# A change to a kernel

A Trainium2 kernel in Tile. Each change is traced through the code before it is run; then its result is given, and at the end why.

## The inputs

From the reference program:

~~~python
D_MODEL = 2048
BATCH = 1
SEQ = 256
DEPTH = 1
CHUNK = 64
Q_BLOCK = 128
ATT_HEADS = 4
ATT_HEAD_DIM = 128
ATT_V_DIM = 2 * ATT_HEAD_DIM
ATT_WIDTH = ATT_HEADS * ATT_V_DIM
ROPE_THETA = 10000.0
CONV_CH = D_MODEL - ATT_WIDTH
CONV_WIDTH = 31
QK_COLS = ATT_HEADS * 2 * ATT_HEAD_DIM
IN_COLS = 2 * QK_COLS + ATT_WIDTH + 2 * CONV_CH
MIX_WIDTH = ATT_WIDTH + CONV_CH
FFN_HIDDEN = int(math.ceil(8 * D_MODEL / 3 / 256) * 256)
EPS = 1e-6
LN_EPS = 1e-5
kernel_name = "hybrid_diffattn_conformerconv_block"
_drawn_inputs = setup_inputs
def setup_inputs(seed: int = 0) -> dict:
    key = jax.random.key(seed)
    ks = jax.random.split(key, 20)
    f32 = jnp.float32
    L = DEPTH
    d = ATT_HEAD_DIM
    nrm = lambda k, shape, s: jax.random.normal(k, shape, f32) * s
    return {
        "x": jax.random.normal(ks[0], (BATCH, SEQ, D_MODEL), f32),
        "norm1_g": 1.0 + nrm(ks[1], (L, D_MODEL), 0.02),
        "w_in": nrm(ks[2], (L, D_MODEL, IN_COLS), D_MODEL ** -0.5),
        "q_norm_g": 1.0 + nrm(ks[3], (L, d), 0.02),
        "k_norm_g": 1.0 + nrm(ks[4], (L, d), 0.02),
        "lambda_q1": nrm(ks[5], (L, d), 0.1),
        "lambda_k1": nrm(ks[6], (L, d), 0.1),
        "lambda_q2": nrm(ks[7], (L, d), 0.1),
        "lambda_k2": nrm(ks[8], (L, d), 0.1),
        "subln_g": 1.0 + nrm(ks[9], (L, ATT_V_DIM), 0.02),
        "conv_w": nrm(ks[10], (L, CONV_WIDTH, 1, CONV_CH), CONV_WIDTH ** -0.5),
        "conv_b": nrm(ks[11], (L, CONV_CH), 0.02),
        "conv_ln_g": 1.0 + nrm(ks[12], (L, CONV_CH), 0.02),
        "conv_ln_b": nrm(ks[13], (L, CONV_CH), 0.02),
        "w_out": nrm(ks[14], (L, MIX_WIDTH, D_MODEL), MIX_WIDTH ** -0.5),
        "norm2_g": 1.0 + nrm(ks[15], (L, D_MODEL), 0.02),
        "w_gate": nrm(ks[16], (L, D_MODEL, FFN_HIDDEN), D_MODEL ** -0.5),
        "w_up": nrm(ks[17], (L, D_MODEL, FFN_HIDDEN), D_MODEL ** -0.5),
        "w_down": nrm(ks[18], (L, FFN_HIDDEN, D_MODEL), FFN_HIDDEN ** -0.5),
    }
def setup_inputs(seed=0):
    import zlib
    import numpy as np
    out = dict(_drawn_inputs(seed))
    spreads = {}
    factors = {'norm1_g': 2.857,
     'q_norm_g': 5.88,
     'k_norm_g': 5.66,
     'lambda_k2': 3.823,
     'subln_g': 5.333,
     'conv_b': 3.369,
     'conv_ln_g': 6.362,
     'conv_ln_b': 7.004,
     'norm2_g': 4.373}
    for name, (base, spread) in spreads.items():
        noise = np.random.default_rng([zlib.crc32(name.encode()), seed]).standard_normal(out[name].shape)
        drawn = base * np.exp(spread * noise) if base else spread * noise
        out[name] = __import__('jax').numpy.asarray(drawn.astype(out[name].dtype))
    for name, factor in factors.items():
        out[name] = (out[name] * factor).astype(out[name].dtype)
    return out
~~~

## The kernel

This version passes the check below.

~~~python
import math
from collections import deque
from contextlib import ExitStack
import numpy as np
import concourse.bass as bass
import concourse.tile as tile
from concourse import mybir
from concourse.masks import make_identity
from concourse._compat import with_exitstack
F32 = mybir.dt.float32
F32R = mybir.dt.float32r
AF = mybir.ActivationFunctionType
ALU = mybir.AluOpType
AX = mybir.AxisListType
P = 128
D = 2048
S = 256
NM = S // P
CHUNK = 64
H = 4
DH = 128
E = 2 * DH
CC = 1024
NCT = CC // P
W = 31
FF = 5632
KD = D // P
N = 512
EPS = 1e-6
LN_EPS = 1e-5
LAMBDA_INIT = 0.8 - 0.6 * math.exp(0.0)
THETA = 10000.0
MASKED = -3.0e38
ROWS = (("norm1_g", "g1", KD), ("norm2_g", "g2", KD), ("subln_g", "sg", 2),
        ("conv_b", "cb", NCT), ("conv_ln_g", "lg", NCT), ("conv_ln_b", "lb", NCT))
VECS = ("q_norm_g", "k_norm_g", "lambda_q1", "lambda_k1", "lambda_q2", "lambda_k2")
NR = sum(n for _, _, n in ROWS)
AT = {key: sum(n for _, _, n in ROWS[:i]) for i, (_, key, _) in enumerate(ROWS)}
NK = 2
WARM = 14
DEBUG = 1
AHEAD = 3
RAW_BUFS = 5
AUX = 4
HL_BUFS = 4
KTILE_US = 1.29
TAP_US = 0.396
LO_US = 0.568
FGROUPS = (6, 5)
def rope_constants():
    inv = np.float32(THETA) ** (-np.arange(0, DH, 2, dtype=np.float32) / np.float32(DH))
    ang = np.arange(S, dtype=np.float32)[:, None] * inv[None, :].astype(np.float32)
    c, s = np.cos(ang), np.sin(ang)
    return np.ascontiguousarray(
        np.stack([np.concatenate([c, c], -1), np.concatenate([-s, s], -1)], 1).astype(np.float32)
    )
@with_exitstack
def tile_block(
    ctx: ExitStack,
    tc: tile.TileContext,
    x, w_in, conv_w, w_out, w_gate, w_up, w_down, gains, vecs, rope, out,
):
    nc = tc.nc
    PSUM = bass.MemoryType.PSUM
    act, dve, pool, pe, sp = nc.scalar, nc.vector, nc.gpsimd, nc.tensor, nc.sync
    const = ctx.enter_context(tc.tile_pool(name="const", bufs=1))
    lhs = ctx.enter_context(tc.tile_pool(name="lhs", bufs=KD))
    wp = ctx.enter_context(tc.tile_pool(name="wp", bufs=4))
    small = ctx.enter_context(tc.tile_pool(name="small", bufs=4))
    prestack = ExitStack()
    pre = prestack.enter_context(tc.tile_pool(name="pre", bufs=2))
    acc_ps = ctx.enter_context(tc.tile_pool(name="acc", bufs=4, space=PSUM))
    aux_ps = ctx.enter_context(tc.tile_pool(name="aux", bufs=AUX, space=PSUM))
    h = [const.tile([P, D], F32, tag=f"h{m}", name=f"h{m}") for m in range(NM)]
    ident = const.tile([P, P], F32, tag="ident", name="ident")
    make_identity(nc, ident)
    neghalf = const.tile([P, 8], F32, tag="neghalf", name="neghalf")
    pool.memset(neghalf, -0.5)
    warm = aux_ps.tile([P, N], F32, tag="aux", name="ps_warm")
    for _ in range(WARM):
        pe.transpose(warm[:, :P], ident, ident)
    rows = const.tile([NR, P], F32, tag="rows", name="rows")
    act.dma_start(out=rows, in_=gains)
    act.copy(small.tile([P, 8], F32, tag="rsq", name="first"), neghalf)
    cols = const.tile([P, NR], F32, tag="cols", name="cols")
    def gain_columns():
        ps = aux_ps.tile([P, N], F32, tag="aux", name="ps_cols")
        pe.transpose(ps[:, :NR], rows, ident[:NR, :NR])
        act.copy(cols, ps[:, :NR])
    def col(key, k):
        return cols[:, AT[key] + k : AT[key] + k + 1]
    cw = const.tile([P, NCT, W], F32, tag="cw", name="cw")
    gcs = {}
    neg_lam = const.tile([P, 1], F32, tag="neg_lam", name="neg_lam")
    cw_rows = [pre.tile([W, N], F32, tag="va", name="cw_rows") for _ in range(CC // N)]
    rt = pre.tile([P, NM, 2, DH], F32, tag="vb", name="rt")
    gb = pre.tile([P, 2, DH], F32, tag="p1", name="gb")
    lamv = pre.tile([P, 4, DH], F32, tag="vc", name="lamv")
    for i in range(CC // N):
        pool.dma_start(out=cw_rows[i], in_=conv_w.rearrange("o w i c -> (o w i) c")[:, i * N : (i + 1) * N])
    for t, v in ((gb, vecs[:2]), (lamv, vecs[2:])):
        pool.dma_start(out=t, in_=v.rearrange("(o v) d -> o v d", o=1).to_broadcast(list(t.shape)))
    pool.dma_start(out=rt, in_=rope.rearrange("(m p) c d -> p m c d", p=P))
    def late_constants():
        pw = aux_ps.tile([P, N], F32, tag="aux", name="ps_cw")
        for ct in range(NCT):
            pe.transpose(pw[:, ct * W : (ct + 1) * W], cw_rows[ct * P // N][:, ct * P % N : ct * P % N + P], ident[:W, :W])
        act.copy(cw.rearrange("p c w -> p (c w)"), pw[:, : NCT * W])
        yield
        pool.tensor_scalar(cols[:, AT["sg"] : AT["sg"] + 2], cols[:, AT["sg"] : AT["sg"] + 2],
                           1.0 - LAMBDA_INIT, 0.0, ALU.mult, ALU.add)
        pool.tensor_scalar(gb[:, 0, :], gb[:, 0, :], 1.0 / math.sqrt(DH), 0.0, ALU.mult, ALU.add)
        hd = DH // 2
        for i, key in enumerate("qk"):
            for m in range(NM):
                t = const.tile([P, 2, DH], F32, tag=f"gcs{key}{m}", name=f"gcs{key}{m}")
                pool.tensor_tensor(t[:, 0, :], rt[:, m, 0, :], gb[:, i, :], ALU.mult)
                pool.tensor_tensor(t[:, 1, :hd], rt[:, m, 1, :hd], gb[:, i, hd:], ALU.mult)
                pool.tensor_tensor(t[:, 1, hd:], rt[:, m, 1, hd:], gb[:, i, :hd], ALU.mult)
                gcs[key, m] = t
        lp = pre.tile([P, 2, DH], F32, tag="att", name="lp")
        for i in range(2):
            pool.tensor_tensor(lp[:, i, :], lamv[:, 2 * i, :], lamv[:, 2 * i + 1, :], ALU.mult)
        for _ in range(4):
            yield
        ls = const.tile([P, 2], F32, tag="ls", name="ls")
        dve.tensor_reduce(ls, lp, AX.X, ALU.add)
        yield
        le = const.tile([P, 2], F32, tag="le", name="le")
        act.activation(le, ls, AF.Exp)
        pool.tensor_tensor(neg_lam, le[:, 1:2], le[:, 0:1], ALU.subtract)
        pool.tensor_scalar(neg_lam, neg_lam, 1.0, -LAMBDA_INIT, ALU.mult, ALU.add)
    def rsqrt_mean(dst, ss, n, eps):
        k = dst.shape[-1]
        t = small.tile([P, 8], F32, tag="rsq", name="rsq")
        pool.tensor_scalar(t[:, :k], ss, 1.0 / n, eps, ALU.mult, ALU.add)
        pool.tensor_tensor(dst, t[:, :k], neghalf[:, :k], ALU.pow)
    def lhs_pair(pfx, k):
        hi = lhs.tile([P, S], F32R, tag="lhi", name=f"{pfx}hi{k}")
        lo = lhs.tile([P, S], F32R, tag="llo", name=f"{pfx}lo{k}")
        return hi, lo
    def split_scaled(pair, src, scale):
        hi, lo = pair
        act.activation(hi, src, AF.Copy, scale=scale)
        dve.scalar_tensor_tensor(lo, src, scale, hi.bitcast(F32), ALU.mult, ALU.subtract)
    running = []
    def start(gen):
        running.append(gen)
    def resume():
        for g in list(running):
            if next(g, StopIteration) is StopIteration:
                running.remove(g)
    def lag(n):
        for _ in range(n):
            yield
    held = [0]
    def room(n, hold=0):
        while held[0] + n > AUX:
            yield
        held[0] += hold
    side = deque()
    credit = [0.0]
    def spend(us):
        credit[0] -= us
    def run_side():
        credit[0] = min(credit[0] + KTILE_US, KTILE_US)
        while side and credit[0] > 0:
            us, fn = side.popleft()
            spend(us)
            fn()
    chunks = []
    before = {}
    def block(w, c0, ks, xs, done=None, bkey=None, first=True, last=True):
        ks = list(ks)
        bkey = bkey if bkey is not None else ("b", len(chunks))
        for i in range(0, len(ks), NK):
            part = ks[i : i + NK]
            end = i + NK >= len(ks)
            chunks.append(dict(w=w, k0=part[0], nk=len(part), c0=c0, xs=xs, bkey=bkey,
                               first=first and i == 0, last=last and end, done=done if end else None))
    def split_chunk(fine, w, k0, nk, c0, **_):
        raw = wp.tile([P, NK, N], F32, tag="raw", name="raw", bufs=RAW_BUFS)
        parts = [(c0, N)] if isinstance(c0, int) else c0
        o = 0
        for c, n in parts:
            sp.dma_start(out=raw[:, :nk, o : o + n],
                         in_=w[k0 * P : (k0 + nk) * P, c : c + n].rearrange("(k p) n -> p k n", p=P))
            o += n
        hi = wp.tile([P, NK, N], F32R, tag="whi", name="whi", bufs=HL_BUFS)
        lo = wp.tile([P, NK, N], F32R, tag="wlo", name="wlo", bufs=HL_BUFS)
        step = 1 if fine else nk
        for j in range(0, nk, step):
            js = slice(j, j + step)
            act.copy(hi[:, js, :], raw[:, js, :])
            dve.tensor_tensor(lo[:, js, :], raw[:, js, :], hi[:, js, :].bitcast(F32), ALU.subtract)
        spend(LO_US * nk)
        return hi, lo
    def operand(xs, k):
        while (pair := xs(k)) is None:
            if DEBUG: print("late", k, len(side))
            while side:
                side.popleft()[1]()
            resume()
        return pair
    accs = {}
    def multiply(c, hi, lo):
        key = c["bkey"]
        if c["first"]:
            accs[key] = [acc_ps.tile([P, N], F32, tag="acc", name="acc") for _ in range(NM)]
        ps = accs[key]
        nk = c["nk"]
        for j in range(nk):
            xhi, xlo = operand(c["xs"], c["k0"] + j)
            for m in range(NM):
                ms = slice(m * P, (m + 1) * P)
                pe.matmul(ps[m], xhi[:, ms], hi[:, j, :], start=c["first"] and j == 0, stop=False)
                pe.matmul(ps[m], xlo[:, ms], hi[:, j, :], start=False, stop=False)
        resume()
        run_side()
        for m in range(NM):
            ms = slice(m * P, (m + 1) * P)
            for j in range(nk):
                xhi, _ = operand(c["xs"], c["k0"] + j)
                pe.matmul(ps[m], xhi[:, ms], lo[:, j, :], start=False, stop=c["last"] and j == nk - 1)
        resume()
        run_side()
        if c["done"]:
            start(c["done"](ps))
    def run_chunks():
        ready = deque()
        n = len(chunks)
        i = 0
        for t in range(n):
            while i < min(n, t + 1 + lead(t)):
                if i in before:
                    before[i]()
                ready.append(split_chunk(i < 2, **chunks[i]))
                i += 1
            multiply(chunks[t], *ready.popleft())
        while running:
            resume()
    xT = {}
    rstd1 = [const.tile([P, 1], F32, tag=f"rstd1_{m}", name=f"rstd1_{m}") for m in range(NM)]
    ss1 = [small.tile([P, KD // NK], F32, tag=f"ss1_{m}", name=f"ss1_{m}", bufs=1) for m in range(NM)]
    def square_sum(src, accum, **kw):
        junk = pre.tile([P, N], F32, tag="junk", name="junk", bufs=1)
        act.activation(junk[:, : src.shape[-1]], src, AF.Square, accum_out=accum, **kw)
    def x_load(c):
        cs = slice(c * NK * P, (c + 1) * NK * P)
        for m in range(NM):
            sp.dma_start(out=h[m][:, cs], in_=x[m * P : (m + 1) * P, cs])
    def x_chunk(c):
        for k in range(c * NK, (c + 1) * NK):
            ps = aux_ps.tile([P, N], F32, tag="aux", name="ps_x")
            for m in range(NM):
                pe.transpose(ps[:, m * P : (m + 1) * P], h[m][:, k * P : (k + 1) * P], ident)
            xT[k] = lhs_pair("x", k)
            split_scaled(xT[k], ps[:, :S], col("g1", k))
    def x_squares():
        for c in range(KD // NK):
            while len(xT) < (c + 1) * NK:
                yield
            for m in range(NM):
                square_sum(h[m][:, c * NK * P : (c + 1) * NK * P], ss1[m][:, c : c + 1])
            yield
        for m in range(NM):
            ss = small.tile([P, 1], F32, tag="ss1", name="ss1")
            dve.tensor_reduce(ss, ss1[m], AX.X, ALU.add)
            rsqrt_mean(rstd1[m], ss, D, EPS)
    NB = N // P
    HN = N // 2
    upad = [pre.tile([P, NB, S + W - 1], F32, tag=f"upad{b}", name=f"upad{b}", bufs=1) for b in range(CC // N)]
    for b in range(CC // N):
        pool.memset(upad[b][:, :, : W - 1], 0.0)
    y = pre.tile([P, NCT, S], F32, tag="y", name="y", bufs=1)
    def glu_done(b, ps):
        yield
        sig = []
        for m in range(NM):
            sig.append(pre.tile([P, HN], F32, tag="p1", name="sig"))
            act.activation(sig[m], ps[m][:, :HN], AF.Sigmoid, scale=rstd1[m])
        yield from lag(2)
        us = []
        for m in range(NM):
            u = pre.tile([P, HN], F32, tag="wt", name="u", bufs=4)
            dve.scalar_tensor_tensor(u, ps[m][:, HN:], rstd1[m], sig[m], ALU.mult, ALU.mult)
            us.append(u)
        spend(0.25)
        yield from lag(3)
        yield from room(1)
        pt = aux_ps.tile([P, 2, S], F32, tag="aux", name="ps_u")
        for j in range(2):
            for m in range(NM):
                pe.transpose(pt[:, j, m * P : (m + 1) * P], us[m][:, j * P : (j + 1) * P], ident)
        c0 = 2 * b
        act.copy(upad[c0 // NB][:, c0 % NB : c0 % NB + 2, W - 1 :], pt)
        yield
        for ct in (c0, c0 + 1):
            act.activation(y[:, ct, :], upad[ct // NB][:, ct % NB, :S], AF.Identity,
                           bias=col("cb", ct), scale=cw[:, ct, :1])
        for k in range(1, W):
            for ct in (c0, c0 + 1):
                side.append((TAP_US, lambda k=k, ct=ct: tap(k, ct)))
        if b % 2:
            side.append((0.0, lambda: start(conv_back(b // 2))))
    def tap(k, ct):
        src = upad[ct // NB][:, ct % NB, k : k + S]
        wk = cw[:, ct, k : k + 1]
        dve.scalar_tensor_tensor(y[:, ct, :], src, wk, y[:, ct, :], ALU.mult, ALU.add)
    ytok = {}
    stats = [small.tile([P, 2, dve.BN_STATS_DIM], F32, tag=f"stats{m}", name=f"stats{m}", bufs=1) for m in range(NM)]
    mixc = {}
    mixa = {}
    def conv_back(b):
        pts = []
        yield from room(2, 2)
        for m in range(NM):
            pt = aux_ps.tile([P, N], F32, tag="aux", name="ps_y")
            for i in range(NB):
                pe.transpose(pt[:, i * P : (i + 1) * P], y[:, b * NB + i, m * P : (m + 1) * P], ident)
            pts.append(pt)
        yield
        for m in range(NM):
            dve.bn_stats(stats[m][:, b, :], pts[m])
            yt = upad[b].rearrange("p c s -> p (c s)")[:, m * N : (m + 1) * N]
            act.copy(yt, pts[m])
            ytok[m, b] = yt
        held[0] -= 2
        spend(0.3)
        if b == 0:
            return
        yield
        lnr, lnb = [], []
        for m in range(NM):
            mv = small.tile([P, 2], F32, tag="mv", name="mv")
            dve.bn_aggr(mv, stats[m].rearrange("p a b -> p (a b)"))
            r = small.tile([P, 1], F32, tag="lnr", name="lnr")
            rsqrt_mean(r, mv[:, 1:2], 1.0, LN_EPS)
            nmr = small.tile([P, 1], F32, tag="lnb", name="lnb")
            pool.tensor_tensor(nmr, mv[:, 0:1], r, ALU.mult)
            pool.tensor_scalar(nmr, nmr, -1.0, 0.0, ALU.mult, ALU.add)
            lnr.append(r)
            lnb.append(nmr)
        yield
        yield
        for b in range(2):
            for m in range(NM):
                act.activation(ytok[m, b], ytok[m, b], AF.Identity, bias=lnb[m], scale=lnr[m])
            yield
        for b in range(2):
            for t in range(NB // 2):
                yield from room(1)
                pt = aux_ps.tile([P, 2, S], F32, tag="aux", name="ps_ln")
                for j in range(2):
                    i = 2 * t + j
                    for m in range(NM):
                        pe.transpose(pt[:, j, m * P : (m + 1) * P], ytok[m, b][:, i * P : (i + 1) * P], ident)
                for j in range(2):
                    ct = b * NB + 2 * t + j
                    z = pre.tile([P, S], F32, tag="z", name="z")
                    act.activation(z, pt[:, j, :], AF.Silu, bias=col("lb", ct), scale=col("lg", ct))
                    hi = pre.tile([P, S], F32R, tag="mchi", name=f"mchi{ct}", bufs=NCT)
                    lo = pre.tile([P, S], F32R, tag="mclo", name=f"mclo{ct}", bufs=NCT)
                    act.copy(hi, z)
                    dve.tensor_tensor(lo, z, hi.bitcast(F32), ALU.subtract)
                    mixc[ct] = (hi, lo)
                spend(0.7)
                yield
    v_sb = [pre.tile([P, H * E], F32, tag=f"v{m}", name=f"v{m}", bufs=1) for m in range(NM)]
    qkT = {key: pre.tile([P, 2 * H, S], F32, tag=f"{key}T", name=f"{key}T", bufs=1) for key in "qk"}
    def qk_done(key, b, ps):
        G = N // DH
        yield
        fs = []
        for m in range(NM):
            ss = small.tile([P, G], F32, tag="ssq", name="ssq")
            for j in range(G):
                square_sum(ps[m][:, j * DH : (j + 1) * DH], ss[:, j : j + 1], scale=rstd1[m])
            f = small.tile([P, G], F32, tag="fq", name="fq")
            rsqrt_mean(f, ss, DH, EPS)
            pool.tensor_scalar(f, f, rstd1[m], 0.0, ALU.mult, ALU.add)
            fs.append(f)
            yield from lag(2)
        for m in range(NM):
            qn = pre.tile([P, G, DH], F32, tag="va", name="qn")
            for j in range(G):
                act.activation(qn[:, j, :], ps[m][:, j * DH : (j + 1) * DH], AF.Copy, scale=fs[m][:, j : j + 1])
            yield from lag(2)
            t1 = pre.tile([P, G, DH], F32, tag="vb", name="t1")
            t2 = pre.tile([P, G, DH], F32, tag="vc", name="t2")
            tab = gcs[key, m]
            hd = DH // 2
            bc = lambda ap, n: ap.unsqueeze(1).to_broadcast([P, G, n])
            dve.tensor_tensor(t1, qn, bc(tab[:, 0, :], DH), ALU.mult)
            dve.tensor_tensor(t2[:, :, :hd], qn[:, :, hd:], bc(tab[:, 1, :hd], hd), ALU.mult)
            dve.tensor_tensor(t2[:, :, hd:], qn[:, :, :hd], bc(tab[:, 1, hd:], hd), ALU.mult)
            dve.tensor_tensor(t1, t1, t2, ALU.add)
            spend(1.65)
            yield from lag(4)
            yield from room(1)
            pt = aux_ps.tile([P, G, P], F32, tag="aux", name="ps_qk")
            for j in range(G):
                pe.transpose(pt[:, j, :], t1[:, j, :], ident)
            act.copy(qkT[key][:, b * G : (b + 1) * G, m * P : (m + 1) * P], pt)
        if key == "q":
            yield
            for hd in (2 * b, 2 * b + 1):
                start(attend_scores(hd))
                yield
                yield
    wTs = {}
    def attend_scores(hd):
        scs = []
        yield from room(2, 2)
        for m in range(NM):
            L = (m + 1) * P
            sc = aux_ps.tile([P, 2, S], F32, tag="aux", name="ps_s")
            for c in range(2):
                g = 2 * hd + c
                pe.matmul(sc[:, c, :L], qkT["q"][:, g, m * P : (m + 1) * P], qkT["k"][:, g, :L],
                          start=True, stop=True)
            scs.append(sc)
        yield from lag(2)
        nmxs, prs, sms = [], [], []
        for m in range(NM):
            L = (m + 1) * P
            sc = scs[m]
            dve.memset(sc[:CHUNK, :, L - CHUNK : L], MASKED)
            nmx = small.tile([P, 2], F32, tag="nmx", name="nmx")
            dve.tensor_reduce(nmx, sc[:, :, :L], AX.X, ALU.max, negate=True)
            nmxs.append(nmx)
        spend(0.1)
        yield from lag(3)
        for m in range(NM):
            L = (m + 1) * P
            pr = pre.tile([P, 2, S], F32, tag="pr", name="pr", bufs=4)
            sm = small.tile([P, 2], F32, tag="sm", name="sm")
            for c in range(2):
                act.activation(pr[:, c, :L], scs[m][:, c, :L], AF.Exp, bias=nmxs[m][:, c : c + 1],
                               accum_out=sm[:, c : c + 1])
            prs.append(pr)
            sms.append(sm)
        held[0] -= 2
        yield from lag(2)
        rs, a1s = [], []
        for m in range(NM):
            r = small.tile([P, 2], F32, tag="r", name="r")
            dve.reciprocal(r, sms[m])
            a1 = small.tile([P, 1], F32, tag="a1", name="a1")
            pool.tensor_tensor(a1, r[:, 1:2], neg_lam, ALU.mult)
            rs.append(r)
            a1s.append(a1)
        spend(0.3)
        yield from lag(2)
        p1s = []
        for m in range(NM):
            L = (m + 1) * P
            p1 = pre.tile([P, S], F32, tag="p1", name="p1")
            act.activation(p1[:, :L], prs[m][:, 1, :L], AF.Copy, scale=a1s[m])
            p1s.append(p1)
        yield from lag(2)
        wts = []
        for m in range(NM):
            L = (m + 1) * P
            wt = pre.tile([P, S], F32, tag="wt", name="wt", bufs=4)
            dve.scalar_tensor_tensor(wt[:, :L], prs[m][:, 0, :L], rs[m][:, 0:1], p1s[m][:, :L], ALU.mult, ALU.add)
            wts.append(wt)
        spend(0.4)
        yield from lag(4)
        yield from room(1)
        pt = aux_ps.tile([P, 3, P], F32, tag="aux", name="ps_wt")
        pe.transpose(pt[:, 0, :], wts[0][:, :P], ident)
        pe.transpose(pt[:, 1, :], wts[1][:, :P], ident)
        pe.transpose(pt[:, 2, :], wts[1][:, P:], ident)
        wT = qkT["q"][:, 2 * hd : 2 * hd + 2, :].rearrange("p g s -> p (g s)")[:, : 3 * P].rearrange("p (k s) -> p k s", k=3)
        act.copy(wT, pt)
        wTs[hd] = wT
    def v_done(b, ps):
        yield
        for m in range(NM):
            act.activation(v_sb[m][:, b * N : (b + 1) * N], ps[m], AF.Copy, scale=rstd1[m])
        yield
        for hd in (2 * b, 2 * b + 1):
            start(attend_values(hd))
            yield
    def attend_values(hd):
        while hd not in wTs:
            yield
        wT = wTs.pop(hd)
        rs, atts = [], []
        yield from room(1, 1)
        o = aux_ps.tile([P, NM, E], F32, tag="aux", name="ps_o")
        for m in range(NM):
            for k in range(m + 1):
                pe.matmul(o[:, m, :], wT[:, (0 if m == 0 else 1 + k), :], v_sb[k][:, hd * E : (hd + 1) * E],
                          start=k == 0, stop=k == m)
        yield
        for m in range(NM):
            ss = small.tile([P, 1], F32, tag="sso", name="sso")
            square_sum(o[:, m, :], ss)
            r = small.tile([P, 1], F32, tag="ro", name="ro")
            rsqrt_mean(r, ss, E, EPS)
            rs.append(r)
        yield
        yield
        for m in range(NM):
            at_ = pre.tile([P, E], F32, tag="att", name="att")
            act.activation(at_, o[:, m, :], AF.Copy, scale=rs[m])
            atts.append(at_)
        held[0] -= 1
        yield
        yield from room(1)
        pt = aux_ps.tile([P, 2, S], F32, tag="aux", name="ps_at")
        for e in range(2):
            for m in range(NM):
                pe.transpose(pt[:, e, m * P : (m + 1) * P], atts[m][:, e * P : (e + 1) * P], ident)
        for e in range(2):
            mixa[2 * hd + e] = lhs_pair("a", 2 * hd + e) if hd >= 2 else tuple(
                pre.tile([P, S], F32R, tag=t, name=t, bufs=4) for t in ("mahi", "malo"))
            split_scaled(mixa[2 * hd + e], pt[:, e, :], col("sg", e))
        spend(-0.9)
    hT = {}
    ss2 = [const.tile([P, 4], F32, tag=f"ss2_{m}", name=f"ss2_{m}") for m in range(NM)]
    rstd2 = [const.tile([P, 1], F32, tag=f"rstd2_{m}", name=f"rstd2_{m}") for m in range(NM)]
    def out_done(n, ps):
        cs = slice(n * N, (n + 1) * N)
        for m in range(NM):
            dve.tensor_tensor(h[m][:, cs], h[m][:, cs], ps[m], ALU.add)
        yield
        for t in range(N // P):
            k = n * (N // P) + t
            yield from room(1)
            pt = aux_ps.tile([P, N], F32, tag="aux", name="ps_h")
            for m in range(NM):
                pe.transpose(pt[:, m * P : (m + 1) * P], h[m][:, k * P : (k + 1) * P], ident)
            hT[k] = lhs_pair("h", k)
            split_scaled(hT[k], pt[:, :S], col("g2", k))
            if t % 2:
                yield
        for m in range(NM):
            square_sum(h[m][:, cs], ss2[m][:, n : n + 1])
        if n == D // N - 1:
            yield
            for m in range(NM):
                ss = small.tile([P, 1], F32, tag="ssh", name="ssh")
                dve.tensor_reduce(ss, ss2[m], AX.X, ALU.add)
                rsqrt_mean(rstd2[m], ss, D, EPS)
            yield
            yield
            prestack.close()
            ffn["pool"] = ctx.enter_context(tc.tile_pool(name="ffn", bufs=1))
    ffn = {}
    actT = {}
    sil = {}
    def silu_done(ps):
        yield
        for m in range(NM):
            sil[m] = ffn["pool"].tile([P, N], F32, tag="sil", name="sil", bufs=4)
            act.activation(sil[m], ps[m], AF.Silu, scale=rstd2[m])
    def up_done(j, ps):
        fp = ffn["pool"]
        yield
        aa = []
        for m in range(NM):
            a = fp.tile([P, N], F32, tag="a", name="a", bufs=4)
            dve.scalar_tensor_tensor(a, ps[m], rstd2[m], sil[m], ALU.mult, ALU.mult)
            aa.append(a)
        yield
        for t in range(N // P // 2):
            pt = aux_ps.tile([P, 2, S], F32, tag="aux", name="ps_a")
            for i in range(2):
                for m in range(NM):
                    c = (2 * t + i) * P
                    pe.transpose(pt[:, i, m * P : (m + 1) * P], aa[m][:, c : c + P], ident)
            hi = fp.tile([P, 2, S], F32R, tag="ahi", name="ahi", bufs=FGROUPS[0] * 2)
            lo = fp.tile([P, 2, S], F32R, tag="alo", name="alo", bufs=FGROUPS[0] * 2)
            act.copy(hi, pt)
            dve.tensor_tensor(lo, pt, hi.bitcast(F32), ALU.subtract)
            for i in range(2):
                actT[j * (N // P) + 2 * t + i] = (hi[:, i, :], lo[:, i, :])
            yield
    def down_done(g, n, ps):
        cs = slice(n * N, (n + 1) * N)
        for m in range(NM):
            dve.tensor_tensor(h[m][:, cs], h[m][:, cs], ps[m], ALU.add)
            if g == len(FGROUPS) - 1:
                sp.dma_start(out=out[m * P : (m + 1) * P, cs], in_=h[m][:, cs])
        yield
    QC, KC, VC, AC, GC = 0, 1024, 2048, 3072, 4096
    fx, fh, fa = xT.get, hT.get, actT.get
    fm = lambda k: mixa.get(k) if k < 8 else mixc.get(k - 8)
    for b in range(CC // HN):
        block(w_in, [(GC + b * HN, HN), (AC + b * HN, HN)], range(KD), fx, lambda ps, b=b: glu_done(b, ps))
    for b in range(2):
        block(w_in, KC + b * N, range(KD), fx, lambda ps, b=b: qk_done("k", b, ps))
        block(w_in, QC + b * N, range(KD), fx, lambda ps, b=b: qk_done("q", b, ps))
    for b in range(2):
        block(w_in, VC + b * N, range(KD), fx, lambda ps, b=b: v_done(b, ps))
    for ks, first, last in ((range(0, 4), True, False), (range(4, 8), False, False), (range(8, 16), False, True)):
        for n in range(2):
            block(w_out, n * N, ks, fm, (lambda ps, n=n: out_done(n, ps)) if last else None,
                  bkey=("o", n), first=first, last=last)
    for n in range(2, 4):
        block(w_out, n * N, range(16), fm, lambda ps, n=n: out_done(n, ps))
    j0 = 0
    for g, nb in enumerate(FGROUPS):
        for j in range(j0, j0 + nb):
            block(w_gate, j * N, range(KD), fh, silu_done)
            block(w_up, j * N, range(KD), fh, lambda ps, j=j: up_done(j, ps))
        for n in range(D // N):
            block(w_down, n * N, range(j0 * 4, (j0 + nb) * 4), fa, lambda ps, g=g, n=n: down_done(g, n, ps))
        j0 += nb
    XC = KD // NK
    lead = lambda t: 1 if t < XC else AHEAD
    def x_first(c):
        if c + 1 < XC:
            x_load(c + 1)
        x_chunk(c)
    for c in range(XC):
        before[c] = lambda c=c: x_first(c)
    before[0] = lambda: (x_load(0), gain_columns(), x_first(0))
    before[2] = lambda: (x_first(2), start(x_squares()))
    before[5] = lambda: (x_first(5), start(late_constants()))
    run_chunks()
_FLAT = {"x": (S, D), "w_in": (D, 5120), "conv_w": (1, W, 1, CC), "w_out": (D, D), "w_gate": (D, FF),
         "w_up": (D, FF), "w_down": (FF, D)}
def kernel(**inputs):
    import concourse.bacc as _bacc
    from concourse.bass_utils import run_bass_kernel_spmd as _run
    nc = _bacc.Bacc("TRN2", target_bir_lowering=False, num_devices=1)
    arrays, args = {}, []
    given = {name: np.asarray(inputs[name]).reshape(shape) for name, shape in _FLAT.items()}
    given["gains"] = np.concatenate([np.asarray(inputs[name]).reshape(n, P) for name, _, n in ROWS])
    given["vecs"] = np.concatenate([np.asarray(inputs[name]).reshape(1, DH) for name in VECS])
    given["rope"] = rope_constants()
    for name, a in given.items():
        a = np.ascontiguousarray(a)
        arrays[f"in_{name}_dram"] = a
        args.append(nc.dram_tensor(f"in_{name}_dram", a.shape, mybir.dt.from_np(a.dtype), kind="ExternalInput").ap())
    args.append(nc.dram_tensor("out_0_dram", (S, D), F32, kind="ExternalOutput").ap())
    with tile.TileContext(nc) as tc, tc.manual_schedule():
        tile_block(tc, *args)
    r = _run(nc, [arrays], core_ids=[0])
    return np.asarray(r.results[0]["out_0_dram"]).reshape(1, S, D)
~~~

## The check

Each version is built for the chip and then run in the instruction-level simulator with its race detector on. The run must end, and the outputs must be finite and agree with the reference within bounds. A version can fail by a data race, a semaphore race, a deadlock, NaN or inf, wrong values, a read of memory that it has not written, or a refusal by the build. The simulator fills memory that was never written with NaN and refuses most reads of bytes that still belong to an earlier tile. Tile gives a tile its slot at its first write; tiles of one tag take their slots in the order in which the code first writes them, while other ready work may be reordered; a deadlock over slots is found when the kernel is built. The race detector takes semaphore waits and drains, with what follows from them, as order. Queue order serves between TensorE's matmuls and transposes, except in the row-tile case below; on another engine it does not order a compute instruction's write after an earlier compute instruction's read, whatever the distance. It also counts as data races, when nothing orders them, two engines on one PSUM bank and 32-partition quadrant, reads included; two matmuls from different row tiles of one tiling mode into one bank and quadrant; and two Pool instructions in which different Q7 cores both read or both write the same 16 partitions, the cores being counted from each operand's start partition. A wait on an engine's compute instruction covers its earlier compute instructions. Most reads of SBUF or PSUM bytes last written under another tensor's name are refused, padding included.

## Change 1, to the kernel above

~~~diff
--- before.py
+++ after.py
@@ -170,14 +170,14 @@
             fn()
     chunks = []
     before = {}
-    def block(w, c0, ks, xs, done=None, bkey=None, first=True, last=True):
+    def block(w, c0, ks, xs, done=None, bkey=None, first=True, last=True, spare=False):
         ks = list(ks)
         bkey = bkey if bkey is not None else ("b", len(chunks))
         for i in range(0, len(ks), NK):
             part = ks[i : i + NK]
             end = i + NK >= len(ks)
             chunks.append(dict(w=w, k0=part[0], nk=len(part), c0=c0, xs=xs, bkey=bkey,
-                               first=first and i == 0, last=last and end, done=done if end else None))
+                               first=first and i == 0, last=last and end, done=done if end else None, spare=spare))
     def split_chunk(fine, w, k0, nk, c0, **_):
         raw = wp.tile([P, NK, N], F32, tag="raw", name="raw", bufs=RAW_BUFS)
         parts = [(c0, N)] if isinstance(c0, int) else c0
@@ -202,11 +202,20 @@
                 side.popleft()[1]()
             resume()
         return pair
+    now=[0]
+    def ev(*a):
+        print('EV',now[0],*a,'held',held[0],'side',len(side))
     accs = {}
     def multiply(c, hi, lo):
         key = c["bkey"]
         if c["first"]:
-            accs[key] = [acc_ps.tile([P, N], F32, tag="acc", name="acc") for _ in range(NM)]
+            if c["spare"]:
+                while held[0] + NM > AUX:
+                    resume()
+                held[0] += NM
+                accs[key] = [aux_ps.tile([P, N], F32, tag="aux", name="acc") for _ in range(NM)]
+            else:
+                accs[key] = [acc_ps.tile([P, N], F32, tag="acc", name="acc") for _ in range(NM)]
         ps = accs[key]
         nk = c["nk"]
         for j in range(nk):
@@ -236,6 +245,7 @@
                     before[i]()
                 ready.append(split_chunk(i < 2, **chunks[i]))
                 i += 1
+            now[0]=t
             multiply(chunks[t], *ready.popleft())
         while running:
             resume()
@@ -274,6 +284,7 @@
         pool.memset(upad[b][:, :, : W - 1], 0.0)
     y = pre.tile([P, NCT, S], F32, tag="y", name="y", bufs=1)
     def glu_done(b, ps):
+        ev('glu_done',b)
         yield
         sig = []
         for m in range(NM):
@@ -312,6 +323,7 @@
     mixc = {}
     mixa = {}
     def conv_back(b):
+        ev('conv_back',b)
         pts = []
         yield from room(2, 2)
         for m in range(NM):
@@ -364,53 +376,58 @@
                     act.copy(hi, z)
                     dve.tensor_tensor(lo, z, hi.bitcast(F32), ALU.subtract)
                     mixc[ct] = (hi, lo)
+                    ev('mixc',ct)
                 spend(0.7)
                 yield
     v_sb = [pre.tile([P, H * E], F32, tag=f"v{m}", name=f"v{m}", bufs=1) for m in range(NM)]
     qkT = {key: pre.tile([P, 2 * H, S], F32, tag=f"{key}T", name=f"{key}T", bufs=1) for key in "qk"}
     def qk_done(key, b, ps):
-        G = N // DH
-        yield
-        fs = []
-        for m in range(NM):
-            ss = small.tile([P, G], F32, tag="ssq", name="ssq")
-            for j in range(G):
-                square_sum(ps[m][:, j * DH : (j + 1) * DH], ss[:, j : j + 1], scale=rstd1[m])
-            f = small.tile([P, G], F32, tag="fq", name="fq")
-            rsqrt_mean(f, ss, DH, EPS)
-            pool.tensor_scalar(f, f, rstd1[m], 0.0, ALU.mult, ALU.add)
-            fs.append(f)
-            yield from lag(2)
-        for m in range(NM):
-            qn = pre.tile([P, G, DH], F32, tag="va", name="qn")
-            for j in range(G):
-                act.activation(qn[:, j, :], ps[m][:, j * DH : (j + 1) * DH], AF.Copy, scale=fs[m][:, j : j + 1])
-            yield from lag(2)
-            t1 = pre.tile([P, G, DH], F32, tag="vb", name="t1")
-            t2 = pre.tile([P, G, DH], F32, tag="vc", name="t2")
-            tab = gcs[key, m]
-            hd = DH // 2
-            bc = lambda ap, n: ap.unsqueeze(1).to_broadcast([P, G, n])
-            dve.tensor_tensor(t1, qn, bc(tab[:, 0, :], DH), ALU.mult)
-            dve.tensor_tensor(t2[:, :, :hd], qn[:, :, hd:], bc(tab[:, 1, :hd], hd), ALU.mult)
-            dve.tensor_tensor(t2[:, :, hd:], qn[:, :, :hd], bc(tab[:, 1, hd:], hd), ALU.mult)
-            dve.tensor_tensor(t1, t1, t2, ALU.add)
-            spend(1.65)
-            yield from lag(4)
-            yield from room(1)
-            pt = aux_ps.tile([P, G, P], F32, tag="aux", name="ps_qk")
-            for j in range(G):
-                pe.transpose(pt[:, j, :], t1[:, j, :], ident)
-            act.copy(qkT[key][:, b * G : (b + 1) * G, m * P : (m + 1) * P], pt)
+        ev('qk_done',key,b)
+        for m in range(NM):
+            yield
+            start(qk_rows(key, b, m, ps[m]))
+            yield
         if key == "q":
-            yield
             for hd in (2 * b, 2 * b + 1):
                 start(attend_scores(hd))
-                yield
-                yield
+                yield from lag(4)
+    placed = set()
+    def qk_rows(key, b, m, ps):
+        G = N // DH
+        ss = small.tile([P, G], F32, tag="ssq", name="ssq")
+        for j in range(G):
+            square_sum(ps[:, j * DH : (j + 1) * DH], ss[:, j : j + 1], scale=rstd1[m])
+        f = small.tile([P, G], F32, tag="fq", name="fq")
+        rsqrt_mean(f, ss, DH, EPS)
+        pool.tensor_scalar(f, f, rstd1[m], 0.0, ALU.mult, ALU.add)
+        yield from lag(2)
+        qn = pre.tile([P, G, DH], F32, tag="va", name="qn")
+        for j in range(G):
+            act.activation(qn[:, j, :], ps[:, j * DH : (j + 1) * DH], AF.Copy, scale=f[:, j : j + 1])
+        yield from lag(2)
+        t1 = pre.tile([P, G, DH], F32, tag="vb", name="t1")
+        t2 = pre.tile([P, G, DH], F32, tag="vc", name="t2")
+        tab = gcs[key, m]
+        hd = DH // 2
+        bc = lambda ap, n: ap.unsqueeze(1).to_broadcast([P, G, n])
+        dve.tensor_tensor(t1, qn, bc(tab[:, 0, :], DH), ALU.mult)
+        dve.tensor_tensor(t2[:, :, :hd], qn[:, :, hd:], bc(tab[:, 1, :hd], hd), ALU.mult)
+        dve.tensor_tensor(t2[:, :, hd:], qn[:, :, :hd], bc(tab[:, 1, hd:], hd), ALU.mult)
+        dve.tensor_tensor(t1, t1, t2, ALU.add)
+        spend(1.65)
+        yield from lag(4)
+        yield from room(1)
+        pt = aux_ps.tile([P, G, P], F32, tag="aux", name="ps_qk")
+        for j in range(G):
+            pe.transpose(pt[:, j, :], t1[:, j, :], ident)
+        act.copy(qkT[key][:, b * G : (b + 1) * G, m * P : (m + 1) * P], pt)
+        placed.add((key, b, m))
     wTs = {}
     def attend_scores(hd):
         scs = []
+        while not all((key, hd // 2, m) in placed for key in "qk" for m in range(NM)):
+            yield
+        yield
         yield from room(2, 2)
         for m in range(NM):
             L = (m + 1) * P
@@ -475,7 +492,9 @@
         wT = qkT["q"][:, 2 * hd : 2 * hd + 2, :].rearrange("p g s -> p (g s)")[:, : 3 * P].rearrange("p (k s) -> p k s", k=3)
         act.copy(wT, pt)
         wTs[hd] = wT
+        ev('wT',hd)
     def v_done(b, ps):
+        ev('v_done',b)
         yield
         for m in range(NM):
             act.activation(v_sb[m][:, b * N : (b + 1) * N], ps[m], AF.Copy, scale=rstd1[m])
@@ -487,6 +506,7 @@
         while hd not in wTs:
             yield
         wT = wTs.pop(hd)
+        ev('av start',hd)
         rs, atts = [], []
         yield from room(1, 1)
         o = aux_ps.tile([P, NM, E], F32, tag="aux", name="ps_o")
@@ -518,14 +538,18 @@
             mixa[2 * hd + e] = lhs_pair("a", 2 * hd + e) if hd >= 2 else tuple(
                 pre.tile([P, S], F32R, tag=t, name=t, bufs=4) for t in ("mahi", "malo"))
             split_scaled(mixa[2 * hd + e], pt[:, e, :], col("sg", e))
+            ev('mixa',2*hd+e)
         spend(-0.9)
     hT = {}
     ss2 = [const.tile([P, 4], F32, tag=f"ss2_{m}", name=f"ss2_{m}") for m in range(NM)]
     rstd2 = [const.tile([P, 1], F32, tag=f"rstd2_{m}", name=f"rstd2_{m}") for m in range(NM)]
     def out_done(n, ps):
+        ev('out_done',n)
         cs = slice(n * N, (n + 1) * N)
         for m in range(NM):
             dve.tensor_tensor(h[m][:, cs], h[m][:, cs], ps[m], ALU.add)
+        if n == 2:
+            held[0] -= NM
         yield
         for t in range(N // P):
             k = n * (N // P) + t
@@ -597,11 +621,10 @@
     for b in range(2):
         block(w_in, VC + b * N, range(KD), fx, lambda ps, b=b: v_done(b, ps))
     for ks, first, last in ((range(0, 4), True, False), (range(4, 8), False, False), (range(8, 16), False, True)):
-        for n in range(2):
+        for n in range(3):
             block(w_out, n * N, ks, fm, (lambda ps, n=n: out_done(n, ps)) if last else None,
-                  bkey=("o", n), first=first, last=last)
-    for n in range(2, 4):
-        block(w_out, n * N, range(16), fm, lambda ps, n=n: out_done(n, ps))
+                  bkey=("o", n), first=first, last=last, spare=n == 2)
+    block(w_out, 3 * N, range(16), fm, lambda ps: out_done(3, ps))
     j0 = 0
     for g, nb in enumerate(FGROUPS):
         for j in range(j0, j0 + nb):
~~~

### Trace

1. The diff in order.
 - `block` gains `spare`, stored in each chunk dict; `split_chunk` takes it through `**_`.
 - `now` and `ev` are added; they only print.
 - `multiply`: a spare block takes two `aux` PSUM tiles instead of two `acc` tiles and adds `NM` to `held[0]`.
 - `run_chunks` sets `now[0]`.
 - `qk_done` becomes a starter of two `qk_rows` generators, one per row tile; tags `ssq`, `fq`, `va`, `vb`, `vc`, `aux`.
 - `attend_scores` waits on the Python set `placed`; the gap between the two heads becomes `lag(4)`.
 - `out_done` gives back `held` when `n == 2`.
 - The split `w_out` loops cover n = 0, 1, 2; only n = 3 stays a plain 16-k block.

2. PSUM space. Pools `acc` and `aux` keep four bufs each, one bank per tile: 8 of 8 banks, unchanged. o0 and o1 take 4 acc slots; o2 takes 2 aux slots. The n = 3 block needs two acc slots, those of o0, read by `dve.tensor_tensor(h[m][:, cs], ..., ps[m], ALU.add)` in `out_done(0)`. The last parts of o1 and o2 follow o0 with four chunks each, two resumes per chunk, so that read is emitted long before.

3. Accumulation flags of o2. Six operand groups (k 0-3, 4-7, 8-15) make 2 + 2 + 4 chunks. `start=c["first"] and j == 0` is true only for k = 0, once for each m, each m in its own bank. The Trainium skill's PSUM page says a first matmul clears the bits of its bank and quadrants; transposes for other aux tiles land in other banks, so they cannot clear this group. `stop` comes only with k = 15 on the lo product. The sum is complete.

4. Can the `held` count stick, in `while held[0] + NM > AUX: resume()` or in `operand`? Holders are `attend_scores` (2, returned after Exp), `conv_back` (2, returned after the copy), and `attend_values` (1, returned before its second `room(1)`). None needs more room while holding. With o2 holding 2, one more pair or two singles fit, and each runs on to its release. `operand` drains `side` and resumes, so conv and attention finish. `out_done(2)` returns its 2 in its first step, right after the adds. Python cannot loop for ever here.

5. Can a transient aux tile want a slot that o2 keeps? At most held = 4 live tiles, and `room(1)` admits a transient only at held <= 3. Users without `room` are `x_chunk`, `gain_columns`, `late_constants` and `up_done`: the first three end in the first blocks, the last comes after `out_done(2)`. A free slot therefore exists for each admitted tile, slots being handed out from those released.

6. `qk_rows` timing, with R1 the first resume of `qk_done`. Rows 0 is started at R2 and runs from R3; rows 1 is started at R4 and runs from R5. `qn` is written at R5 and R7, `t1` and `t2` at R7 and R9, transposes are at R11 and R13. Each of `va`, `vb`, `vc` has two slots; a block spans 8 chunks, 16 resumes, so the next block's first `qn` comes at R21, after both transposes. `gcs` and `cols` are made in the first blocks, long before K0 ends at chunk 40.

7. Is q or k read before it is written? `placed.add` follows `act.copy(qkT...)`, and `attend_scores` requires all four (key, m) entries of its b. The tensors carry one name each, so the scores matmuls depend on those copies. The `wT` overlay covers only its own two g indices of `qkT["q"]`, whose score reads were emitted earlier. Closed.

8. Do the heads stay apart? Scores of hd 0 first run at R6, hd 1 at R10, but both wait on `placed`, completed at R13 by rows 1, which precedes them in `running`. With held = 0 both emit their matmuls at R14: held reaches 4. From there they run in step: memset R16, Exp R19, reciprocal R21, `p1` R23, `wt` R25. So the four-resume gap vanishes. Tags: `pr` 4 of 4, `wt` 4 of 4, `nmx`, `sm`, `r`, `a1` 4 of 4.

9. Tag `p1` has only the pool's two bufs. At R23, ACT is given hd 0's two `p1` tiles and then hd 1's two; the second pair must wait for hd 0's `wt` on DVE, written in the code at R25. Between them lies a `split_chunk`: `act.copy(hi...)` and `dve.tensor_tensor(lo...)`. Were both queues held strictly to code order, ACT would stand at hd 1's `p1`, DVE at `lo`, and neither would reach `wt`: a deadlock. But the rule as stated orders only first writes within one tag and lets other ready work be reordered. The `hi` copies are ready, `lo` follows, and hd 0's `wt` needs only its own `p1`, `pr` and `r`. It then frees both slots. The dependency graph has no cycle. What `tc.manual_schedule()` alters is not printed, so this remains the weak place.

10. Order in `lhs`: x pairs release after V; a4-a7 take 4 slots, h0-h11 take 12, and h12-h15 reuse a slots, whose last matmul is in block 3 before `out_done(3)`. No inversion. `prestack.close()` still sits in `out_done(3)`, after all mixing operands were used.

11. Engine legality: the new code uses the same operators on the same memories; PSUM is read by ACT and DVE only, and fp32 out of TensorE goes to aux. `out_done(2)` reads one PSUM input per DVE instruction. Tile's semaphores cover the moved reads, and aux and acc tiles never share a bank.

12. Forecast: values, banks and counts hold. The riskiest new access is hd 1's `p1` write, which waits for `wt` of hd 0; it closes because other ready work may pass it. A deadlock under a strict code order is the main remaining danger. A pass is the likelier outcome, by a modest margin.

Verdict before the run: it passes the check (chance of passing: 57 in 100).

### Result

The version deadlocked.

~~~text
DeadlockException: Deadlock detected!
Tile p1_1943 (needed by I-1944, InstActivation from kernel.py::476) is waiting for a slot of tag 'p1' (without tag= or offset=, a tile's tag is its name) of pool 'pre' (bufs=2); all of that tag's slots are held by p1_1939, p1_1941.
Tile raw_2101 (needed by I-2102, InstDMACopy from kernel.py::186) is waiting for a slot of tag 'raw' (without tag= or offset=, a tile's tag is its name) of pool 'wp' (bufs=5); all of that tag's slots are held by raw_1962, raw_1994, raw_2018, raw_2056, raw_2078.
If the tiles on a line above must be live at the same time, raise bufs= for their tag or give some of them another tag.
  line 664, in kernel: with tile.TileContext(nc) as tc, tc.manual_schedule():
~~~

## Trying a fix

Step 9 found it: `p1_1939` and `p1_1941` are head 0's pair, `p1_1943` is head 1's first, needed by I-1944. Code order is kept, so step 8's lost gap is fatal. `raw_2101` merely queues behind. Repair: separate the heads after the `placed` wait, without more SBUF.

~~~diff
--- before.py
+++ after.py
@@ -428,5 +428,5 @@
         while not all((key, hd // 2, m) in placed for key in "qk" for m in range(NM)):
             yield
-        yield
+        yield from lag(1 + 4 * (hd % 2))
         yield from room(2, 2)
         for m in range(NM):
~~~

The even head still scores at R14, the odd one at R18. Head 0 emits `p1` at R23 and `wt` at R25; head 1's `p1` follows at R27, after both slots' last reads. Buffer counts and space stay. `held` peaks at 4 and falls when Exp is emitted. Remaining risk: the later attention gap meeting `attend_values`, whose `att` tag has two slots, or the new `aux` accumulator hiding another slot cycle. Counts suggest neither, so a pass is likely. Chance of passing: 85 in 100.

The patched version passed the check.

The pass confirms that separating the two heads frees the `p1` slots and that no second fault stops this build; the patched version was not run on a chip. It cures the fault and restores the change's four-resume gap, giving up only the heads running in step. `attend_values` deserves the same count: its heads start one resume apart, a wait in `room(1, 1)` can merge them, and `att` has two slots; a lag ahead of that wait would not part heads that it merges.

## Why change 1 failed

The check's own rule is that tiles of one tag take their slots in the order in which the code writes them; where code order is also kept on the engines, as here under `tc.manual_schedule()`, a release must not stand behind a write that waits for it. That the order was not rearranged is inferred from the message. Before the change, heads started two yields apart with no common wait on `placed`, so the first `wt` was emitted ahead of the second head's `p1`.

On a chip. The build stops while the instructions are being ordered, so no program exists and nothing reaches a chip.

The trace in hindsight. Step 9 went wrong, after step 8 had correctly found that the "four-resume gap vanishes". It wrote the cycle out and then dropped it because the rule "lets other ready work be reordered"; step 12 repeats this as "other ready work may pass it". Leave to reorder was taken as a promise of rescue, though step 9 itself called `tc.manual_schedule()` the weak place. The comparison with the printed version before the change, whose write order fits two slots, was not made.

Step 3 miscounts: o2 has three operand groups, not six; its 2 + 2 + 4 chunks are right. Step 5's list of `aux` users without `room` leaves out `ps_warm`, which is used only at the start, so its conclusion stands. The patched version passes with the gap restored and the two slots unchanged.

To carry over. When a change moves a wait into staggered generators, recompute whether they still run apart, and count each tag's first writes before the reads that release its slots, in emission order; do not count on reordering to break a cycle in a kernel built under `tc.manual_schedule()`.
